# A change to a kernel

A Trainium2 kernel in raw Bass. Each change is traced through the code before it is run; then its result is given, and at the end why.

## The inputs

From the reference program:

~~~python
D_MODEL = 1024
BATCH = 1
SEQ = 1024
DEPTH = 2
HEAD_DIM = 64
BRANCH_WIDTH = D_MODEL
A_Q_HEADS = BRANCH_WIDTH // HEAD_DIM
A_KV_HEADS = 2
A_WINDOW = 128
B_Q_HEADS = BRANCH_WIDTH // HEAD_DIM
B_KV_HEADS = 4
B_PAIRS = ((128, 1), (512, 4), (2048, 16))
N_GROUPS = len(B_PAIRS)
BLOCK = 128
ROT_DIM = HEAD_DIM // 4
ROPE_THETA = 500000.0
EPS = 1e-6
N_MIXERS = 2
N_A = (DEPTH + 1) // 2
N_B = DEPTH // 2
A_COLS = (A_Q_HEADS + 2 * A_KV_HEADS) * HEAD_DIM + BRANCH_WIDTH
B_GROUP_COLS = (B_Q_HEADS + 2 * B_KV_HEADS) * HEAD_DIM
B_COLS = N_GROUPS * B_GROUP_COLS + BRANCH_WIDTH
SCALE = HEAD_DIM ** -0.5
GRID_W = 64
CTX_LEN = 256
N_HEADS = 8
KV_HEADS = 2
GROUP = N_HEADS // KV_HEADS
HEAD_DIM_2 = D_MODEL // N_HEADS
Q_DIM = N_HEADS * HEAD_DIM_2
KV_DIM = KV_HEADS * HEAD_DIM_2
AXIS_DIM = HEAD_DIM_2 // 2
AXIS_PAIRS = AXIS_DIM // 2
ROPE_THETA_2 = 10000.0
Q_BLOCK = 128
ATTN_SCALE = 1.0 / math.sqrt(HEAD_DIM_2)
POOL_WINDOWS = (2, 4, 8, 16)
D_FF = 2816
CONV_W = 3
def setup_inputs(seed=0):
    out = dict(first_inputs(seed))
    for name, value in second_inputs(seed + 1).items():
        if name != "x":
            out[name + "_2"] = value
    return out
def setup_inputs(seed=0):
    import zlib
    import numpy as np
    out = dict(_drawn_inputs(seed))
    spreads = {}
    factors = {'norm_a': 8.0,
     'q_gain_a': 8.0,
     'k_gain_a': 8.0,
     'sinks_a': 8.0,
     'norm_b': 8.0,
     'q_gain_b': 8.0,
     'k_gain_b': 8.0,
     'g_pre_mix_2': 30.28,
     'g_post_ffn_2': 23.6,
     'g_q_2': 64.0,
     'g_k_2': 64.0,
     'b_pool_2': 200.0,
     'pool_scale_2': 200.0,
     'conv_b_2': 200.0,
     'c_2': 2.736,
     'ctx_2': 8.0,
     'c_ctx_2': 8.0,
     'b_mod_2': 8.0,
     'g_post_mix_2': 50.023,
     'g_pre_ffn_2': 8.0,
     'w_qkv_2': 8.0,
     'w_o_2': 8.0,
     'w_pool_2': 8.0,
     'w_up_2': 2.721,
     'conv_w_2': 2.99,
     'w_down_2': 2.721}
    for name, (base, spread) in spreads.items():
        noise = np.random.default_rng([zlib.crc32(name.encode()), seed]).standard_normal(out[name].shape)
        drawn = base * np.exp(spread * noise) if base else spread * noise
        out[name] = __import__('jax').numpy.asarray(drawn.astype(out[name].dtype))
    for name, factor in factors.items():
        out[name] = (out[name] * factor).astype(out[name].dtype)
    return out
~~~

## The kernel

This version passes the check below. Parts that the changes do not touch are left out, as marked.

~~~python
from contextlib import ExitStack
import numpy as np
import concourse.bass as bass
from concourse import mybir
F32 = mybir.dt.float32
F32R = mybir.dt.float32r
ALU = mybir.AluOpType
ACT = mybir.ActivationFunctionType
AX_X = mybir.AxisListType.X
P = 128
D = 1024
KT = D // P
# ... lines 13 to 27 left out
FT = 2816 // P
DFF = 2816
class Count:
    made = []
    def __init__(self, nc, ctx, name):
        self.sem, self.base = ctx.enter_context(nc.semaphore(name)), 0
        Count.made.append(self)
    def at(self, n):
        return self.base + n
    def passed(self, n):
        self.base += n
class Core:
    def __init__(self, nc, ctx):
        self.nc, self.ctx, self.n = nc, ctx, 0
# ... lines 42 to 53 left out
        self.sums = Count(nc, ctx, "sums")
# ... lines 55 to 92 left out
        self.up_used = Count(nc, ctx, "up_used")
        self.down_hi = Count(nc, ctx, "down_hi")
        self.down_lo = Count(nc, ctx, "down_lo")
# ... lines 96 to 125 left out
        self.pooled_act = Count(nc, ctx, "pooled_act")
        self.pooled_dve = Count(nc, ctx, "pooled_dve")
        self.mixed = Count(nc, ctx, "mixed")
        self.mixed_squared = Count(nc, ctx, "mixed_squared")
        self.mixed_mean = Count(nc, ctx, "mixed_mean")
        self.mixed_rstd = Count(nc, ctx, "mixed_rstd")
        self.mixed_scaled = Count(nc, ctx, "mixed_scaled")
        self.x_next = Count(nc, ctx, "x_next")
        self.n_squared = Count(nc, ctx, "n_squared")
        self.n_mean = Count(nc, ctx, "n_mean")
        self.n_rstd = Count(nc, ctx, "n_rstd")
        self.n_rows = Count(nc, ctx, "n_rows")
        self.n_turned = Count(nc, ctx, "n_turned")
        self.n_columns = Count(nc, ctx, "n_columns")
        self.n_high = Count(nc, ctx, "n_high")
        self.n_low = Count(nc, ctx, "n_low")
        self.n_columns_dve = Count(nc, ctx, "n_columns_dve")
        self.combined = Count(nc, ctx, "combined")
        self.combined_high = Count(nc, ctx, "combined_high")
        self.combined_low = Count(nc, ctx, "combined_low")
        self.combined_low_dve = Count(nc, ctx, "combined_low_dve")
        self.weight_sums = Count(nc, ctx, "weight_sums")
        self.products = Count(nc, ctx, "products")
        self.parts_act = Count(nc, ctx, "parts_act")
        self.parts_dve = Count(nc, ctx, "parts_dve")
        self.bias_high = Count(nc, ctx, "bias_high")
        self.bias_rows = Count(nc, ctx, "bias_rows")
        self.pool_ready = Count(nc, ctx, "pool_ready")
        self.row_vectors = Count(nc, ctx, "row_vectors")
        self.post_row = Count(nc, ctx, "post_row")
        self.pre_rows = Count(nc, ctx, "pre_rows")
        self.constants = Count(nc, ctx, "constants")
        self.mod_landed0 = Count(nc, ctx, "mod_landed0")
        self.mod_landed1 = Count(nc, ctx, "mod_landed1")
        self.mod_landed2 = Count(nc, ctx, "mod_landed2")
        self.mod_used = Count(nc, ctx, "mod_used")
        self.mod_sums = Count(nc, ctx, "mod_sums")
        self.mod_turned = Count(nc, ctx, "mod_turned")
        self.mod_reduced = Count(nc, ctx, "mod_reduced")
        self.beside0 = Count(nc, ctx, "beside0")
        self.beside1 = Count(nc, ctx, "beside1")
        self.x_kept = Count(nc, ctx, "x_kept")
        self.early0 = Count(nc, ctx, "early0")
        self.early1 = Count(nc, ctx, "early1")
        self.early2 = Count(nc, ctx, "early2")
        self.early3 = Count(nc, ctx, "early3")
        self.gates0 = Count(nc, ctx, "gates0")
        self.gates1 = Count(nc, ctx, "gates1")
        self.weights_dve = Count(nc, ctx, "weights_dve")
        self.weighed = Count(nc, ctx, "weighed")
        self.earlier_pool = Count(nc, ctx, "earlier_pool")
        self.folded = Count(nc, ctx, "folded")
        self.normed = Count(nc, ctx, "normed")
        self.gated = Count(nc, ctx, "gated")
        self.values_high = Count(nc, ctx, "values_high")
        self.values_low = Count(nc, ctx, "values_low")
        self.first_query = Count(nc, ctx, "first_query")
        self.one_over = Count(nc, ctx, "one_over")
        self.unit_raw = Count(nc, ctx, "unit_raw")
        self.unit_high = Count(nc, ctx, "unit_high")
        self.gate_stored = Count(nc, ctx, "gate_stored")
    def mark(self):
        return [c.base for c in Count.made]
    def enter(self, mark):
        for c, base in zip(Count.made, mark):
            c.base = base
    def sb(self, stack, name, shape, dt=F32):
        self.n += 1
# ... lines 194 to 199 stand in the diff
    def __init__(self, core, st, w, chunk0=0, at=None):
        self.core, self.w, self.chunk0, self.cw = core, w, chunk0, w.shape[3]
        if at is None:
            self.raw = core.sb(st, "w_raw", [P, self.HALVES, KT // self.HALVES, self.cw])
            self.hi = core.sb(st, "w_hi", [P, self.RING, self.cw], F32R)
            self.lo = core.sb(st, "w_lo", [P, self.RING, self.cw], F32R)
        else:
            row, place = 4 * self.cw, core.nc.alloc_sbuf_tensor_at
            core.n += 1
            self.raw = place(f"w_raw_{core.n}", [P, self.HALVES, KT // self.HALVES, self.cw], F32, offset=at)
            self.hi = place(f"w_hi_{core.n}", [P, self.RING, self.cw], F32R, offset=at + KT * row)
            self.lo = place(f"w_lo_{core.n}", [P, self.RING, self.cw], F32R, offset=at + (KT + self.RING) * row)
    def load(self, sp, c, h):
        KH = KT // self.HALVES
        sp.dma_start(self.raw[:, h], self.w[self.chunk0 + c, :, h * KH:(h + 1) * KH, :])\
          .then_inc((self.core.raw0, self.core.raw1)[h].sem, 16)
    def split(self, pool, c, k, raws=0, highs=0):
        core, KH = self.core, KT // self.HALVES
        h, s = k // KH, k % self.RING
        if k % KH == 0:
            landed = (core.raw0, core.raw1)[h]
            pool.wait_ge(landed.sem, landed.at(raws + 16 * (c + 1)))
            pool.nop(nofuse=True)
        pool.tensor_copy(self.hi[:, s], self.raw[:, h, k % KH]).then_inc(core.high.sem, 1)
        pool.wait_ge(core.high.sem, core.high.at(highs + c * KT + k + 1))
        pool.nop(nofuse=True)
        pool.tensor_tensor(self.lo[:, s], self.raw[:, h, k % KH], self.hi[:, s].bitcast(F32), ALU.subtract)\
            .then_inc(core.split.sem, 1)
    def first_loads(self, sp):
        for h in range(self.HALVES):
            self.load(sp, 0, h)
    def split_one(self, pool, k):
        core = self.core
        pool.wait_ge(core.raw0.sem, core.raw0.at(16))
        pool.nop(nofuse=True)
        raw, hi, lo = (x.rearrange("p o n -> p (o n)") for x in
                       (self.raw[:, 0, bass.ds(k, 1)], self.hi[:, bass.ds(k, 1)], self.lo[:, bass.ds(k, 1)]))
        pool.tensor_copy(hi, raw).then_inc(core.high.sem, 1)
        pool.wait_ge(core.high.sem, core.high.at(k + 1))
        pool.nop(nofuse=True)
        pool.tensor_tensor(lo, raw, hi.bitcast(F32), ALU.subtract).then_inc(core.split.sem, 1)
    def first_splits(self, pool, done=0):
        for k in range(done, self.RING):
            self.split(pool, 0, k)
def mixer_out(core, T, unsplit, old, weights, X, modulation, context):
    nc, (t_hi, t_lo), ps = core.nc, T, core.ps
    KH, CHUNKS, RING = KT // weights.HALVES, 2, weights.RING
    EARLY = 10
    modulation.SLOTS = 2
    with ExitStack() as st:
        modulation.buffers(st)
        assert nc.sbuf_base <= context.at
        with nc.Block() as block:
            @block.sync
            def _(sp):
                modulation.load(sp, 0)
                context.load_rows(sp)
                modulation.load(sp, 1)
                for k in range(2):
# ... lines 259 to 303 left out
            def _(dve):
                def add(c):
                    cols = slice(512 * c, 512 * c + 512)
# ... lines 307 to 376 left out
    at = (i % 4) * 2 * P + i // 4
# ... lines 378 to 380 left out
        self.core, self.source = core, source
    def buffers(self, st, tiles):
        core = self.core
        self.tiles = tiles
# ... lines 385 to 392 left out
        core = self.core
# ... lines 394 to 398 left out
        core, ss, rs = self.core, self.ss[:, s:s + 1], self.rs[:, s:s + 1]
# ... lines 400 to 410 left out
        core = self.core
# ... lines 412 to 416 left out
        core = self.core
# ... lines 418 to 420 left out
def turn(core, tiles, stage, T=None, scale=None, shift=None, plain=None, ahead=None, kept=None):
# ... lines 422 to 425 left out
        tmp = core.sb(st, "columns", [P, 2, KT, P])
# ... lines 427 to 524 left out
        self.tiles = tiles
# ... lines 526 to 539 left out
class Group:
    def __init__(self, dilation, first, prev, gain, rotary, masks, drams, result=None, earlier=None, gate=None, sink=None, row_factors=None):
# ... lines 542 to 545 left out
        self.dilation, self.first, self.final = dilation, first, result is None
        self.result, self.earlier, self.gate = (None if rows is None else self.by_tiles(rows) for rows in (result, earlier, gate))
# ... lines 548 to 557 left out
    def columns(self, out, u, t):
        features = slice(2 * u, 2 * u + 2) if isinstance(u, int) else bass.ds(2 * u, 2)
# ... lines 560 to 564 left out
        self.core, self.w, self.raw = core, w, raw
# ... lines 566 to 569 left out
        core = self.core
# ... lines 571 to 574 left out
        core = self.core
# ... lines 576 to 581 left out
def mixer(core, T, w, groups, masks, columns, unit_tiles, ahead=None, by_fours=None):
# ... lines 583 to 602 left out
    with ExitStack() as st:
# ... lines 604 to 636 left out
        def pt_bank(half):
            return core.ps[:, 5 + half, :].rearrange("p (h c k) -> p h c k", h=2, c=2)
# ... lines 639 to 651 left out
        def walk(eng, step):
# ... lines 653 to 655 left out
                    def at(stage, t=t, i=i):
                        lag = LAG[stage]
                        if isinstance(i, int) and not 0 <= i - lag < ITEMS:
                            return None
                        group = cur if t >= lag else before
                        if group is None:
                            return None
                        return At(i - lag, (t - lag) % TILES, group, u if t >= lag else u - 1)
# ... lines 664 to 668 left out
            for n, group in enumerate(() if SHARED else groups):
# ... lines 670 to 690 left out
        with nc.Block() as block:
            @block.sync
            def _(sp):
                KH = KT // 2
                def load(u, h):
                    cols = slice(0, UCOLS if not SHARED or u % 2 == 0 else QUAD * HD)
                    sp.dma_start(raw[:, h * KH:(h + 1) * KH, cols], w[u, :, h * KH:(h + 1) * KH, cols]).then_inc((core.raw0, core.raw1)[h].sem, 16)
                def step(sp, at, t, i, u, more):
# ... lines 699 to 702 left out
                    if t in (0, KH) and more:
# ... lines 704 to 707 left out
                        elif has_two_more(u, more):
# ... lines 709 to 744 left out
            def _(pool):
                def split(u, k):
                    cols = slice(0, UCOLS if not SHARED or u % 2 == 0 else QUAD * HD)
# ... lines 748 to 752 left out
                def step(pool, at, t, i, u, more):
                    if more:
                        if t % (KT // 2) == 0:
                            half = (core.raw0, core.raw1)[t // (KT // 2)]
                            pool.wait_ge(half.sem, half.at(u * 16 + 32))
# ... lines 758 to 762 left out
                    elif ahead and isinstance(u, int) and u == NG * UNITS - 1 and 3 <= t < 3 + ahead.RING:
# ... lines 764 to 825 left out
            def _(pe):
# ... lines 827 to 843 left out
                def score(a):
# ... lines 845 to 847 left out
                    for h in range(QUAD):
                        rows = slice(h % 2 * HD, h % 2 * HD + HD)
# ... lines 850 to 852 left out
                def turn(a):
# ... lines 854 to 860 left out
                    elif a.g.final and not (isinstance(a.i, int) and a.i - 5 < FINAL):
# ... lines 862 to 864 left out
                def step(pe, at, t, i, u, more):
# ... lines 866 to 877 left out
                    if a:
                        pe.wait_ge(core.probs.sem, core.probs.at(4 * a.i + 4))
                        for half in range(2):
                            out = (core.probs_t_dve, core.probs_t_act)[half]
                            pe.wait_ge(out.sem, out.at(a.i + 1))
                            for n in range(2):
                                for c in a.slots:
                                    last = nc.tensor.transpose(pt_bank(half)[:, n, c], pr[:, a.par, 2 * half + n, c], core.ident[:])
# ... lines 886 to 1003 left out
            def _(dve):
# ... lines 1005 to 1015 left out
                for n, g in enumerate(groups):
# ... lines 1017 to 1134 left out
    for c, each, more in ((core.split, 1, 0), (core.high, 1, -KT), (core.acc, 1, 0), (core.acc_used_act, 1, 1), (core.sq, 1, 0),
                          (core.sums, 1, 0), (core.rstd, 1, 0), (core.rot_dve, 1, 0), (core.links_pool, 2, 0), (core.rot_pool, 2, 0), (core.scores, 1, 0), (core.least, 4, 4), (core.probs, 4, 0),
                          (core.probs_t, 2, 4), (core.probs_t_dve, 1, 1), (core.probs_t_act, 1, 1), (core.pv, 1, 2),
                          (core.heads_out, 1, 1), (core.kq_out_dve, 1, 0), (core.raw0, 2, 0), (core.raw1, 2, 0)):
# ... lines 1139 to 1166 left out
def latent_attention(core, q, columns, first, rotary, kT_hi, kT_lo, v, v_low, ahead, first_columns, columns_of_first_head):
# ... lines 1168 to 1177 left out
    with ExitStack() as st:
# ... lines 1179 to 1189 left out
        total = core.sb(st, "sums", [P, 4])
# ... lines 1191 to 1193 left out
        with nc.Block() as block:
# ... lines 1195 to 1219 left out
            def _(pe):
# ... lines 1221 to 1229 left out
                def scores(pe, n, t, h, first=False):
# ... lines 1231 to 1233 left out
                    for part, (a, b) in enumerate(PARTS):
# ... lines 1235 to 1246 left out
                def turn_probs(pe, n, h, factors_of):
                    pe.wait_ge(core.probs.sem, core.probs.at(n + 1))
                    for g in range(3):
                        for x, kt in enumerate(GROUPS[g]):
# ... lines 1251 to 1255 left out
                def out(pe, p, j, half):
                    if half == 0:
# ... lines 1258 to 1263 left out
                    for kt in HALF_KEYS[half]:
# ... lines 1265 to 1269 left out
                    if half == 1:
# ... lines 1271 to 1293 left out
                for half in range(2):
                    out(pe, p, QH2 // 2 - 1, half)
# ... lines 1296 to 1298 left out
            def _(pool):
# ... lines 1300 to 1332 left out
                def tile(pool, t, first, more):
                    for h in range(QH2):
# ... lines 1335 to 1343 left out
                        elif not more:
# ... lines 1345 to 1471 left out
class Combined:
    def __init__(self, core, base):
        self.core = core
# ... lines 1475 to 1479 left out
    def moving(self, part, q, k, pairs=slice(0, PAIRS)):
# ... lines 1481 to 1496 left out
class FeedForward:
# ... lines 1498 to 1501 left out
    def __init__(self, core, combined, base, x_at, y, w_up, w_down, conv, hidden_dram, tail):
        self.core, self.combined, self.y, self.w_up, self.w_down = core, combined, y, w_up, w_down
# ... lines 1504 to 1508 left out
        self.sums = place("up_sums", [P, 3, QUARTER], F32, base + SUMS_AT)
# ... lines 1510 to 1516 left out
        self.down_hi = [high[:, 0], high[:, 1], place("down_high_last", [P, D], F32R, base + LAST_AT)[:]]
        self.down_lo = [low[:, 0], low[:, 1], place("down_low_last", [P, D], F32R, base + LAST_AT + RKB)[:]]
        self.h_raw = place("hidden_columns", [P, 2, 512], F32, base + RAW_AT + 6 * RKB)
        high, low = (place(name, [P, 2, 512], F32R, base + LO0_AT + at * RKB) for name, at in (("hidden_high", 0), ("hidden_low", 1)))
        last = place("hidden_last", [P, 2, 512], F32R, base + LAST_AT + 2 * RKB)
        self.h_hi = [high[:, 0], high[:, 1], last[:, 0]]
        self.h_lo = [low[:, 0], low[:, 1], last[:, 1]]
        self.stored = (core.stored0, core.stored1)
        self.downs = (core.raw2, core.raw3)
    def walk(self, eng, step):
        step(eng, 0, 0)
        step(eng, 1, 1)
        with eng.Fori(1, FT // 2 - 1) as i:
            step(eng, 2 * i, 0)
            step(eng, 2 * i + 1, 1)
        step(eng, FT - 2, 0)
        step(eng, FT - 1, 1)
    def final(self, f):
        return isinstance(f, int) and f == FT - 1
# ... lines 1536 to 1543 left out
    def sync(self, sp):
        core, combined, cv, stored, final = self.core, self.combined, self.cv, self.stored, self.final
# ... lines 1546 to 1553 left out
        sp.wait_ge(core.up_lo.sem, core.up_lo.at(3 * FT))
        sp.wait_ge(core.products.sem, core.products.at(7 * (FT - 1)))
# ... lines 1556 to 1558 left out
        sp.wait_ge(core.stored0.sem, core.stored0.at(8 * FT - 16))
        sp.wait_ge(core.stored1.sem, core.stored1.at(8 * FT - 16))
        load(0, 0, 0)
        load(0, 1, 1)
        sp.wait_ge(core.hidden.sem, core.hidden.at(FT))
        sp.dma_start(self.hidden_dram[FT - 1], cv[:, 1]).then_inc(core.stored1.sem, 16)
        def down(h, f, s):
            if h == 0 and isinstance(f, int) and f == FT - 2:
                sp.wait_ge(core.stored0.sem, core.stored0.at(8 * FT))
            if h == 0 and final(f):
                sp.wait_ge(core.stored1.sem, core.stored1.at(8 * FT))
            if h == 1 or not isinstance(f, int) or f > 1:
                sp.wait_ge(core.down_lo.sem, core.down_lo.at(2 * (h * FT + f) - 2))
                load(h, f, s)
        self.walk(sp, lambda sp, f, s: down(0, f, s))
        for f in range(FT):
# ... lines 1575 to 1579 left out
        core = self.core
# ... lines 1581 to 1586 left out
        core = self.core
# ... lines 1588 to 1594 left out
        core = self.core
# ... lines 1596 to 1600 left out
    def gpsimd(self, pool):
        core = self.core
# ... lines 1603 to 1608 left out
        for f in range(FT):
# ... lines 1610 to 1613 left out
        core = self.core
# ... lines 1615 to 1622 left out
        core = self.core
# ... lines 1624 to 1632 left out
        core = self.core
# ... lines 1634 to 1637 left out
    def scalar(self, act):
        core, gate, val, cv, bank, final, high = self.core, self.gate, self.val, self.cv, self.bank, self.final, self.high
        conv, stored, downs = self.conv, self.stored, self.downs
        def split(h, f, s):
            n = h * FT + f
# ... lines 1643 to 1646 left out
            elif to < 2:
                need(act, core.up_used, FT - 1 if isinstance(f, int) and n == FT else n - 1 - h)
            act.activation(self.down_hi[to], self.down_raw[:, s], ACT.Copy).then_inc(core.down_hi.sem, 1)
            act.activation(self.h_hi[to], self.h_raw[:, s], ACT.Copy).then_inc(core.down_hi.sem, 1)
# ... lines 1651 to 1679 left out
        def down(h, f, s):
            if not final(f):
                split(h, f + 1, 1 - s)
            elif h == 0:
                split(1, 0, 0)
        for h in range(2):
            if h == 0:
                self.walk(act, lambda act, f, s: down(0, f, s))
            else:
                for f in range(FT):
# ... lines 1690 to 1697 left out
        core = self.core
# ... lines 1699 to 1703 left out
        core = self.core
# ... lines 1705 to 1717 left out
    def vector(self, dve):
        core, gate, val, cv, bank, final = self.core, self.gate, self.val, self.cv, self.bank, self.final
        conv, TOK = self.conv, TILES * P
        w0, w2 = (lambda f: conv[:, 0, bass.ds(f, 1)]), (lambda f: conv[:, 2, bass.ds(f, 1)])
        def split(h, f, s):
            n = h * FT + f
            to = self.slot(h, f, s)
            dve.wait_ge(core.down_hi.sem, core.down_hi.at(2 * n + 1))
            dve.tensor_tensor(self.down_lo[to], self.down_raw[:, s], self.down_hi[to].bitcast(F32), ALU.subtract).then_inc(core.down_lo.sem, 1)
            dve.wait_ge(core.down_hi.sem, core.down_hi.at(2 * n + 2))
            dve.tensor_tensor(self.h_lo[to], self.h_raw[:, s], self.h_hi[to].bitcast(F32), ALU.subtract).then_inc(core.down_lo.sem, 1)
# ... lines 1729 to 1764 left out
        def down(h, f, s):
            if not final(f):
                split(h, f + 1, 1 - s)
            elif h == 0:
                split(1, 0, 0)
        for h in range(2):
            if h == 0:
                self.walk(dve, lambda dve, f, s: down(0, f, s))
            else:
                for f in range(FT):
                    down(1, f, f % 2)
                    core.enter(self.tail.mark)
                    self.tail.vector_early(dve, f)
                    core.enter(self.mark)
            for b in range(1, 0 if h and self.tail.TAKES_SUMS else 8, 2):
                dve.wait_ge(core.acc.sem, core.acc.at(8 * h + b + 1))
                dve.tensor_copy(self.y[:, 4 * h + b // 2, 512:D], core.ps[:, b, :]).then_inc(core.acc_used_dve.sem, 1)
    def product(self, n, s, first, last):
        nc, (w, z, b, start, _) = self.core.nc, self.ORDER[n]
        out, again = self.bank(s, b)[:, first * P:last * P], {} if start and first == 0 else {"skip_group_check": True}
        for k in range(4):
            a_hi, a_lo = self.hi[s][:, w, k], self.lo[s][:, w, k]
            z_hi, z_lo = (self.combined.moving(part, z, k, slice(first, last)) for part in range(2))
            nc.tensor.matmul(out, a_hi, z_hi, start=(start and k == 0 and first == 0), stop=False, **again)
            nc.tensor.matmul(out, a_hi, z_lo, start=False, stop=False, **again)
            done = nc.tensor.matmul(out, a_lo, z_hi, start=False, stop=(k == 3), **again)
        return done
    def first_half(self, pe, n):
        core = self.core
        core.enter(self.mark)
        pe.wait_ge(core.up_lo.sem, core.up_lo.at(self.ORDER[n][4]))
        self.product(n, 0, 0, PAIRS // 2)
    def tensor(self, pe):
        core, nc, final = self.core, self.core.nc, self.final
        h_hi, h_lo, down_hi, down_lo = self.h_hi, self.h_lo, self.down_hi, self.down_lo
        def first_step(pe):
            for n in self.FIRST_ORDER:
                if n == 0:
                    pe.wait_ge(core.n_low.sem, core.n_low.at(-1))
                elif n == 1:
                    pe.wait_ge(core.combined_low_dve.sem, core.combined_low_dve.at(0))
                elif n == 2:
                    pe.wait_ge(core.combined_low.sem, core.combined_low.at(0))
                elif n == 3:
                    pe.wait_ge(core.parts_act.sem, core.parts_act.at(1))
                elif n == 4:
                    pe.wait_ge(core.parts_dve.sem, core.parts_dve.at(1))
                elif n == 5:
                    pe.wait_ge(core.n_low.sem, core.n_low.at(0))
                    pe.wait_ge(core.parts_act.sem, core.parts_act.at(2))
                pe.wait_ge(core.up_lo.sem, core.up_lo.at(self.ORDER[n][4]))
                self.product(n, 0, PAIRS // 2 if n in self.HALVED else 0, PAIRS).then_inc(core.products.sem, 1)
        def step(pe, f, s):
            if isinstance(f, int) and f == 0:
                return first_step(pe)
            for n, (w, z, b, start, part) in enumerate(self.ORDER):
                pe.wait_ge(core.up_lo.sem, core.up_lo.at(3 * f + part))
                if n == 0:
                    need(pe, core.parts_act, 3 * f - 3)
                elif start:
                    need(pe, core.parts_dve, 5 * f - 10 + (2, 3, 5)[b - 1])
                elif b == 1:
                    pe.wait_ge(core.parts_dve.sem, core.parts_dve.at(5 * f + 1))
                else:
                    pe.wait_ge(core.parts_act.sem, core.parts_act.at(3 * f + (1, 0, 2)[b]))
                self.product(n, s, 0, PAIRS).then_inc(core.products.sem, 1)
        self.walk(pe, step)
        for h in range(2):
            def down(pe, f, s):
                begin, end = isinstance(f, int) and f == 0, final(f)
# ... lines 1835 to 1840 stand in the diff
                        pe.wait_ge(core.parts_dve.sem, core.parts_dve.at(5 * (FT - 1 + b // 4)))
                    if begin and h == 1:
                        used = (core.acc_used_act, core.acc_used_dve)[b % 2]
                        pe.wait_ge(used.sem, used.at(b // 2 + 1))
                    out, t, cols = core.ps[:, b, :], slice((b // 2) * P, (b // 2) * P + P), slice((b % 2) * 512, (b % 2) * 512 + 512)
                    for to in (0, 2) if h == 1 and end else (s,):
                        nc.tensor.matmul(out, h_hi[to][:, t], down_hi[to][:, cols], start=begin, stop=False)
                        nc.tensor.matmul(out, h_hi[to][:, t], down_lo[to][:, cols], start=False, stop=False)
                        last = nc.tensor.matmul(out, h_lo[to][:, t], down_hi[to][:, cols], start=False, stop=(end and to == self.slot(h, f, s)))
                    if end:
                        last.then_inc(core.acc.sem, 1)
                if not end:
                    last.then_inc(core.up_used.sem, 1)
            self.walk(pe, down)
    def passed(self):
        core = self.core
        for c, n in ((core.raw0, 16 * FT), (core.up_hi, 3 * FT), (core.up_lo, 3 * FT), (core.weight_sums, 4 * FT), (core.products, 7 * FT),
                     (core.parts_act, 3 * FT), (core.parts_dve, 5 * FT), (core.gate_mid, FT), (core.gate_used, 2 * FT), (core.expo, FT),
                     (core.hidden, FT), (core.stored0, 8 * FT), (core.stored1, 8 * FT), (core.raw2, 32 * FT), (core.raw3, 32 * FT),
                     (core.down_hi, 4 * FT), (core.down_lo, 4 * FT), (core.up_used, 2 * (FT - 1) - 1), (core.acc, 16),
                     (core.acc_used_act, 4 if self.tail.TAKES_SUMS else 8), (core.acc_used_dve, 4 if self.tail.TAKES_SUMS else 8)):
            c.passed(n)
class OutWeights:
    def __init__(self, core, base, w):
        self.core, self.w = core, w
        core.n += 1
        at = core.nc.alloc_sbuf_tensor_at
        self.raw = at(f"out_raw_{core.n}", [P, 2, KT // 2, 512], F32, offset=base)
        K = RKB // 4
        self.first = at(f"out_split_first_{core.n}", [P, 2, 4, 512], F32R, offset=base + 168 * K)
        self.rest_high = at(f"out_high_rest_{core.n}", [P, 4, 512], F32R, offset=base + 140 * K)
        self.rest_low = at(f"out_low_rest_{core.n}", [P, 3, 512], F32R, offset=base + 148 * K)
        self.last_low = at(f"out_low_last_{core.n}", [P, 512], F32R, offset=base + 184 * K)
    def high(self, k):
        return self.first[:, 0, k] if k < 4 else self.rest_high[:, k - 4]
    def low(self, k):
        return self.first[:, 1, k] if k < 4 else self.rest_low[:, k - 4] if k < KT - 1 else self.last_low[:]
    def load(self, sp, c, h):
        sp.dma_start(self.raw[:, h], self.w[c, :, 4 * h:4 * h + 4, :]).then_inc((self.core.raw0, self.core.raw1)[h].sem, 16)
    def split(self, pool, c, k):
        core, n = self.core, c * KT + k
        if k % 4 == 0:
            landed = (core.raw0, core.raw1)[k // 4]
            pool.wait_ge(landed.sem, landed.at(16 * c + 16))
            pool.nop(nofuse=True)
        pool.tensor_copy(self.high(k), self.raw[:, k // 4, k % 4]).then_inc(core.high.sem, 1)
        pool.wait_ge(core.high.sem, core.high.at(n + 1))
        pool.nop(nofuse=True)
        pool.tensor_tensor(self.low(k), self.raw[:, k // 4, k % 4], self.high(k).bitcast(F32), ALU.subtract).then_inc(core.split.sem, 1)
    def first_loads(self, sp):
        for h in range(2):
            self.load(sp, 0, h)
class OutProjection:
    SLOTS = TILES + 2
    SPLIT_EARLY = KT // 2
    def __init__(self, core, base, X, kept, factor_row, scale, shift, weights, ahead):
        self.core, self.X, self.kept, self.weights, self.combined = core, X, kept, weights, ahead.combined
        self.factor_row, self.scale, self.shift, self.ahead = factor_row, scale, shift, ahead
        at, K = core.nc.alloc_sbuf_tensor_at, RKB // 4
        self.first_columns = at("out_first_columns", [P, TILES, 2, P], F32R, offset=base + 154 * K)
        self.T = at("out_columns", [P, TILES, 2, KT, P], F32R, offset=base + 48 * K)
        self.tmp = [at(f"out_normed_columns{j}", [P, 2, 2, QUARTER], F32, offset=base + K * a) for j, a in enumerate((34, 76, 90, 140))]
        self.old = [at(f"out_old_rows{m}", [P, D], F32, offset=base + K * a) for m, a in enumerate((28, 42, 48, 52, 56, 60, 64, 84))]
        self.nrows = at("out_normed_rows", [P, 2, D], F32, offset=base + RAW_AT)
        self.factor = at("out_factor", [P, D], F32, offset=base + SUMS_AT)
        stats = core.stats[:, 0:6 * TILES].rearrange("p (n m) -> p n m", m=TILES)
        self.ss, self.rs = stats[:, 0:3], stats[:, 3:5]
    def tile_at(self, i, lag):
        m = i - lag
        return m if 0 <= m < TILES else None
    def own(self, j):
        t = self.tmp[j]
        return t[:, 0, 0], t[:, 0, 1], t[:, 1, 0], t[:, 1, 1]
    def whole(self, j):
        return self.tmp[j][:].rearrange("p m h n -> p (m h n)")
    def landed(self, eng, m):
        ready = (self.core.ready0, self.core.ready1)[m % 2]
        eng.wait_ge(ready.sem, ready.at(16 * (m // 2) + 16))
    def projected(self, eng, m):
        eng.wait_ge(self.core.acc.sem, self.core.acc.at(TILES + m + 1))
    def turn_bank(self, m):
        return 6 if m == TILES - 1 else 2 if m % 2 else 4
    def first_weights_split(self, eng):
        core = self.core
# ... lines 1925 to 1928 left out
        core, weights = self.core, self.weights
# ... lines 1930 to 1952 left out
        core, rs, weights = self.core, self.rs, self.weights
# ... lines 1954 to 1971 left out
    def scalar(self, act):
        core, X, T, ps = self.core, self.X, self.T, self.core.ps
        columns = X[:].rearrange("p m (k t) -> p k m t", t=P)
# ... lines 1975 to 2006 left out
        def high(m):
# ... lines 2008 to 2012 left out
            elif m >= 4:
# ... lines 2014 to 2055 left out
        for part in range(2):
            combined_high(3, part)
    def vector(self, dve):
        core, X, T, rs, ps = self.core, self.X, self.T, self.rs, self.core.ps
        columns = X[:].rearrange("p m (k t) -> p k m t", t=P)
        for n, k in enumerate((*range(1, KT), 0)):
# ... lines 2062 to 2123 left out
        for part in range(2):
# ... lines 2125 to 2129 left out
        for part in range(2):
            combined(3, part)
        combined_low(2, 1)
        for part in range(2):
            combined_low(3, part)
    def tensor(self, pe):
        core, nc, ps, T, weights = self.core, self.core.nc, self.core.ps, self.T, self.weights
# ... lines 2137 to 2198 left out
        core, n = self.core, TILES
# ... lines 2200 to 2208 left out
class Final:
    TAKES_SUMS = True
    def __init__(self, core, base, X, kept, factor_row, out):
        self.core, self.X, self.kept, self.factor_row, self.out = core, X, kept, factor_row, out
        at = core.nc.alloc_sbuf_tensor_at
# ... lines 2214 to 2217 left out
    def sync_early(self, sp, f):
        core = self.core
# ... lines 2220 to 2224 left out
        if f >= FT - EARLY:
            self.store(sp, f - (FT - EARLY))
    def store(self, sp, m):
        core = self.core
        sp.wait_ge(core.x_new.sem, core.x_new.at(m + 1))
        sp.dma_start(self.out[0, m * P:(m + 1) * P, :], self.X[:, m]).then_inc(core.loads.sem, 16)
    def sync(self, sp):
        core = self.core
# ... lines 2233 to 2235 left out
        for half in range(2):
            cols = slice(512 * half, 512 * half + 512)
            sp.wait_ge(core.x_new.sem, core.x_new.at(TILES + half))
# ... lines 2239 to 2244 left out
        core = self.core
# ... lines 2246 to 2265 left out
        core, rs = self.core, self.rs
# ... lines 2267 to 2276 left out
        core, y = self.core, self.X[:, m]
# ... lines 2278 to 2287 left out
    def vector(self, dve):
        core, X = self.core, self.X
        dve.wait_ge(core.ready1.sem, core.ready1.at(16 * (TILES - EARLY)))
        for m in range(EARLY, TILES):
# ... lines 2292 to 2295 left out
            for cols in (slice(0, D),) if m < TILES - 1 else (slice(0, 512), slice(512, D)):
# ... lines 2297 to 2301 left out
        core, n = self.core, TILES
# ... lines 2303 to 2305 left out
def opening(core, I, T, X, vec, vcol, nsink, c_row, row_factors, modulation, gate_rows, unit, columns_at):
    nc, (t_hi, t_lo) = core.nc, T
    KH, CHUNKS = KT // 2, 2
    arrived = (core.raw2, core.raw3, core.early0, core.early1, core.early2, core.early3, core.gates0, core.gates1)
    with ExitStack() as st:
        core.sb(st, "w_first_units", [P, 3, KT, UCOLS])
        columns = nc.alloc_sbuf_tensor_at("x_columns", [P, KT, TILES * P], F32, offset=columns_at)
# ... lines 2313 to 2318 left out
        modulation.sums = core.sb(st, "mod_sums", [P, 2, modulation.blocks])
# ... lines 2320 to 2322 left out
        sums = core.sb(st, "row_sums", [P, TILES])
        gain = vcol("norm_a")
        with nc.Block() as block:
# ... lines 2326 to 2361 left out
            def _(pool):
# ... lines 2363 to 2391 left out
                for k in range(KT):
                    if k % KH == 0:
                        half = (core.raw0, core.raw1)[k // KH]
                        pool.wait_ge(half.sem, half.at(32))
# ... lines 2396 to 2465 left out
class Modulation:
    SLOTS = 3
    def __init__(self, core, w, first, blocks, rows, outs, bias, both=0):
        self.core, self.w, self.first, self.blocks, self.both = core, w, first, blocks, both
# ... lines 2470 to 2474 left out
        self.sums = self.core.sb(st, "mod_sums", [P, len(self.rows), self.blocks])
# ... lines 2476 to 2478 left out
        core = self.core
        if q >= self.SLOTS:
            sp.wait_ge(core.mod_sums.sem, core.mod_sums.at(self.before(2 * (q - self.SLOTS + 1))))
        at = self.first + 2 * q
        sp.dma_start(self.raw[:, q % self.SLOTS], self.w[at:at + 2].rearrange("b p n -> p b n")).then_inc(self.landed[q % self.SLOTS].sem, 16)
    def products(self, dve, a, b):
        core = self.core
# ... lines 2486 to 2496 left out
    def shift(self, dve):
        core = self.core
        dve.wait_ge(core.mod_sums.sem, core.mod_sums.at(self.before(self.blocks)))
        for v, out in enumerate(self.outs):
            n = self.both if v else self.blocks
            cols = slice(self.first, self.first + n)
            dve.tensor_tensor(out[:, cols], self.sums[:, v, 0:n], self.bias[:, cols], ALU.add)
    def passed(self):
        for s, c in enumerate(self.landed[:self.SLOTS]):
            c.passed(16 * len(range(s, self.pairs, self.SLOTS)))
        self.core.mod_sums.passed(self.before(self.blocks))
def out_and_gate(core, T, unsplit, old, kept, weights, w_gate, norm_row, X, modulation, gate_rows, w_unit, units):
    nc, (t_hi, t_lo), ps = core.nc, T, core.ps
    KH, EARLY = KT // 2, 16
    with ExitStack() as st:
# ... lines 2512 to 2525 left out
        def raw_landed(pool, n):
            h = (n % KT) // KH
            half = (core.raw0, core.raw1)[h]
            pool.wait_ge(half.sem, half.at(16 * (n // KT) + 16))
# ... lines 2530 to 2542 left out
        with nc.Block() as block:
# ... lines 2544 to 2589 left out
            def _(pool):
                def split(n):
# ... lines 2592 to 2594 left out
                    elif KH <= n < KT or KT + KH < n < 2 * KT:
                        pool.wait_ge(core.split_used.sem, core.split_used.at(n - KH + 1 if n < KT else n - KT + 1))
                    elif n >= 2 * KT + KH:
# ... lines 2598 to 2645 left out
            def _(dve):
                def add(c, m):
                    cols = slice(512 * c, 512 * c + 512)
# ... lines 2649 to 2675 left out
            def _(pe):
# ... lines 2677 to 2695 left out
                for k in range(KT):
# ... lines 2697 to 2702 left out
                    for m in range(TILES):
# ... lines 2704 to 2706 left out
                        elif m == TILES - 1:
# ... lines 2708 to 2758 left out
        place, at = core.nc.alloc_sbuf_tensor_at, CONTEXT_AT
        self.core, self.rows_dram, self.w, self.gain, self.scales, self.shifts, self.pre = core, rows, w, gain, scales, shifts, pre
# ... lines 2761 to 2766 left out
        self.at = at - 12 * D
# ... lines 2768 to 2771 left out
        core = self.core
# ... lines 2773 to 2780 left out
        core = self.core
# ... lines 2782 to 2785 left out
        core = self.core
# ... lines 2787 to 2791 left out
        core = self.core
# ... lines 2793 to 2799 left out
        core = self.core
# ... lines 2801 to 2806 left out
        core = self.core
# ... lines 2808 to 2810 left out
        core = self.core
# ... lines 2812 to 2818 left out
        core = self.core
# ... lines 2820 to 2825 left out
        core = self.core
# ... lines 2827 to 2831 left out
        core, made = self.core, (self.core.n_columns, self.core.n_columns_dve)[t]
# ... lines 2833 to 2835 left out
        core = self.core
# ... lines 2837 to 2840 left out
        core, n = self.core, CTX_TILES
# ... lines 2842 to 2847 left out
        self.core, self.X, self.tables, self.gain_dram = core, X, tables, gain
# ... lines 2849 to 2851 left out
        self.sums = core.sb(st, "query_sums", [P, QH2])
# ... lines 2853 to 2860 left out
        core = self.core
# ... lines 2862 to 2865 left out
        done = self.core.first_query
# ... lines 2867 to 2869 left out
        core, done = self.core, self.core.first_query
# ... lines 2871 to 2877 left out
        core, done = self.core, self.core.first_query
# ... lines 2879 to 2897 left out
        core = self.core
# ... lines 2899 to 2901 left out
class Latents:
    HIGHS = {0: range(0, 6), 1: range(6, 8), 2: range(8, 16)}
    LOWS = {0: range(0, 3), 1: range(3, 8)}
    def __init__(self, core, st, front, X, kept, w, gain_k, tables, tables_dram, kT, v, rows, lines, context, first):
        self.core, self.X, self.kept, self.w, self.gain_k_dram = core, X, kept, w, gain_k
# ... lines 2907 to 2912 left out
        self.raw = [at(f"query_weights_raw{n}", [P, 2, 512], F32, offset=place) for n, place in
                    enumerate((front, front + RKB, first.rows_at, first.rows_at + RKB))]
# ... lines 2915 to 2931 left out
    def halves(self, t):
# ... lines 2933 to 2952 left out
    def gpsimd(self, pool):
# ... lines 2954 to 2963 left out
        for t in range(ALL_TILES):
# ... lines 2965 to 2975 left out
            if t >= CTX_TILES:
                n = t - CTX_TILES
                a, b, c, sn = self.halves(t)
# ... lines 2979 to 3051 left out
    def vector(self, dve):
# ... lines 3053 to 3075 left out
        def keys_low(t):
            cols = slice(t * P, (t + 1) * P)
# ... lines 3078 to 3080 left out
        for t in range(ALL_TILES):
# ... lines 3082 to 3105 left out
            if t >= CTX_TILES:
                m = t - CTX_TILES
                a, b, c, sn = self.halves(t)
# ... lines 3109 to 3218 left out
class PoolMix:
    TAKES_SUMS = True
    def __init__(self, core, base, x_at, X, kept, rows, I, scale, shift, ahead):
# ... lines 3222 to 3224 left out
        def at(name, shape, dt, offset):
            return core.nc.alloc_sbuf_tensor_at(f"{name}_{core.n}", shape, dt, offset=base + int(offset * RKB))
# ... lines 3227 to 3233 left out
        split = [(at(f"pool_rows_high{m}", [P, D], F32R, a), at(f"pool_rows_low{m}", [P, D], F32R, b)) for m, (a, b) in enumerate(places)]
# ... lines 3235 to 3246 left out
        self.beside = [at("rows_beside_even", [P, D // 2], F32R, 46.125), at("rows_beside_odd", [P, D // 2], F32R, 38)]
# ... lines 3248 to 3271 left out
    def sync_early(self, sp, f):
# ... lines 3273 to 3293 left out
        if f == FT - 2:
# ... lines 3295 to 3300 left out
    def load_beside(self, sp, p):
# ... lines 3302 to 3310 left out
        for rows in before + after + ends:
            n = 16 if at >= 16 and ends else 8
            for half in range(2):
                to = slice(64 * half + at, 64 * half + at + n)
                sp.dma_start(self.beside[p % 2][to].bitcast(F32), rows[:, 512 * half:512 * half + 512].bitcast(F32)).then_inc(landed.sem, 16)
# ... lines 3316 to 3321 left out
    def sync(self, sp):
# ... lines 3323 to 3325 left out
        sp.wait_ge(core.down_lo.sem, core.down_lo.at(0))
# ... lines 3327 to 3402 left out
    def scalar_early(self, act, f):
# ... lines 3404 to 3427 left out
        if f == FT - 1:
            act.wait_ge(core.means_low.sem, core.means_low.at(2))
            act.wait_ge(core.bias_rows.sem, core.bias_rows.at(1))
    def scalar(self, act):
        core, X, ps = self.core, self.X, self.core.ps
        def square_sums(m):
            n = m - EARLY
            for half, ss, done in ((0, self.ss_y, core.sq), (1, self.ss_half, core.y_squared)):
                act.wait_ge(core.acc.sem, core.acc.at(2 * n + half + 1 - 8))
                self.square(act, ps[:, 2 * n + half, :], self.junk[:, 0:512], ss[:, m:m + 1], done, (n, m)[half] + 1)
# ... lines 3438 to 3531 left out
    def vector_early(self, dve, f):
        core = self.core
        if f == 0:
            halves = self.bias[:].rearrange("p (k n) -> p k n", n=P)
            dve.wait_ge(core.products.sem, core.products.at(0))
            dve.tensor_scalar(halves, core.ones[0:P // 2].unsqueeze(1).broadcast_to([P // 2, KT, P]), 0.0, None, ALU.mult).then_inc(core.pool_ready.sem, 1)
# ... lines 3538 to 3548 left out
        if f == 14:
            last = slice(P // 2, P // 2 + 1)
# ... lines 3551 to 3591 left out
    def vector(self, dve):
        core, X, ps = self.core, self.X, self.core.ps
        def weigh_sums(m):
            n = m - EARLY
            for half, done in ((0, core.sq), (1, core.y_squared)):
                cols = slice(512 * half, 512 * half + 512)
                dve.wait_ge(done.sem, done.at((n, m)[half] + 1))
                dve.tensor_tensor(X[:, m, cols], ps[:, 2 * n + half, :], self.f_post[:, cols], ALU.mult).then_inc(core.y_scaled.sem, 1)
# ... lines 3600 to 3698 left out
    def tensor(self, pe):
        core, nc, ps, H, L, B = self.core, self.core.nc, self.core.ps, self.H, self.L, self.B
        def pool_pair(p, half):
# ... lines 3702 to 3710 left out
            for b in range(4 * half, 4 * half + 4):
                g, cols = b // 2, slice(b * P, (b + 1) * P)
                out = ps[:, b // 2, (b % 2) * 2 * P:(b % 2 + 1) * 2 * P]
                own, next_to = B[:, g, 1:3], B[:, g, 0:2]
                rows = slice(64 * (b // 4), 64 * (b // 4) + self.beside_rows(p))
# ... lines 3716 to 3718 left out
                nc.tensor.matmul(ends, self.beside[p % 2][rows, (b % 4) * P:(b % 4 + 1) * P], self.E[rows, kind, g], start=False, stop=False)
# ... lines 3720 to 3722 left out
        def mix(m):
# ... lines 3724 to 3730 left out
            for half in range(2):
                bank = ps[:, 4 + half]
                nc.tensor.matmul(bank, self.one[:], self.bias[:, half * 512:half * 512 + 512], start=True, stop=False)
                for g in (2 * half, 2 * half + 1):
# ... lines 3735 to 3785 left out
def in_one_block(core, phases):
# ... lines 3787 to 3789 left out
    end = core.mark()
# ... lines 3791 to 3816 left out
    core.enter(end)
VECTORS = {}
_at = 0
for _name, _n in (("norm_a", 8), ("norm_b", 8), ("g_pre_mix", 16), ("g_post_mix", 16), ("g_pre_ffn", 16), ("g_post_ffn", 16),
                  ("b_mod", 96), ("conv0", 4 * FT), ("conv1", 4 * FT)):
# ... lines 3822 to 3826 left out
def build(nc, I, out, stop=None):
    with ExitStack() as ctx:
# ... lines 3829 to 3851 left out
        hidden_dram = nc.dram_tensor("hidden_columns", (FT, P, TILES * P), F32, kind="Internal").ap()
# ... lines 3853 to 3928 left out
        def feed_forward(i, tail):
            conv = vec[:, VECTORS[f"conv{i}"]:VECTORS[f"conv{i}"] + 4 * FT].rearrange("p (a f) -> p a f", a=4)
# ... lines 3931 to 3976 left out
def constants():
# ... lines 3978 to 3994 left out
    for g, w in enumerate((2, 4, 8, 16)):
# ... lines 3996 to 3998 left out
    one, two = slice(P, 2 * P), slice(2 * P, 3 * P)
# ... lines 4000 to 4004 left out
    for half in (0, P // 2):
        for kind, parts in enumerate((((after, 1),) * 2 + ((first, 0),) * 3, ((before, 0),) * 2 + ((after, 1),) * 2, ((before, 0),) * 2 + ((last, 1),) * 3)):
            at = half
# ... lines 4008 to 4013 left out
def laid_out(a):
# ... lines 4015 to 4019 left out
    w_up = a["w_up_2"].reshape(2, KT, P, 2, FT, P).transpose(0, 4, 2, 3, 1, 5).reshape(2, FT, P, 4, QUARTER)
    arrays = {
# ... lines 4022 to 4029 left out
        "w_up": w_up, "w_down": a["w_down_2"].reshape(2, FT, P, D),
# ... lines 4031 to 4048 left out
~~~

## The check

Each version is built for the chip and then run in the instruction-level simulator with its race detector on. The run must end, and the outputs must be finite and agree with the reference within bounds. A version can fail by a data race, a semaphore race, a deadlock, NaN or inf, wrong values, a read of memory that it has not written, or a refusal by the build. The simulator fills memory that was never written with NaN and refuses most reads of bytes that still belong to an earlier tile.

## Change 1, to the kernel above

~~~diff
--- before.py
+++ after.py
@@ -194,6 +194,11 @@
         return stack.enter_context(self.nc.sbuf_tensor(f"{name}_{self.n}", shape, dt))
 def bcast(ap, n):
     return ap.unsqueeze(2).broadcast_to([ap.shape[0], ap.shape[1], n])
+def beside(nc, lower, upper):
+    for n, (x, w) in enumerate(((0, 0), (0, 1), (1, 0))):
+        for half, (out, first, xs, ws) in ((slice(0, P // 2), lower), (slice(P // 2, P), upper)):
+            last = nc.tensor.matmul(out, xs[x][half], ws[w][half], start=(first and n == 0), stop=False, skip_group_check=True)
+    return last
 class Weights:
     RING = 4
     HALVES = 2
@@ -1835,6 +1840,14 @@
                 if h == 1 and isinstance(f, int) and f == FT - 2:
                     return
                 pe.wait_ge(core.down_lo.sem, core.down_lo.at(2 * (h * FT + f) + 2))
+                def part(b):
+                    t, cols = slice((b // 2) * P, (b // 2) * P + P), slice((b % 2) * 512, (b % 2) * 512 + 512)
+                    return core.ps[:, b, :], False, (h_hi[s][:, t], h_lo[s][:, t]), (down_hi[s][:, cols], down_lo[s][:, cols])
+                if not begin and not end:
+                    for b in range(8):
+                        last = beside(nc, part(b), part((b + 4) % 8))
+                    last.then_inc(core.up_used.sem, 1)
+                    return
                 for b in range(8):
                     if begin and h == 0 and b % 4 == 0:
                         pe.wait_ge(core.parts_act.sem, core.parts_act.at(3 * (FT - 1 + b // 4)))
~~~

### Trace

1. The diff, hunk by hunk.
   - Hunk 1 adds a module function `beside(nc, lower, upper)`. It issues six matmuls, alternating partitions 0-63 (into `lower`'s output) and 64-127 (into `upper`'s output), for the pairs (0,0), (0,1), (1,0). It returns the last matmul.
   - Hunk 2, in `FeedForward.tensor`'s `down`, adds `part(b)` and a branch for trips that are neither begin nor end. It touches PSUM banks 0-7, slot `s` of `h_hi`, `h_lo`, `down_hi`, `down_lo`, and the semaphore `up_used`. Begin and end trips keep the old loop.

2. Which trips take the new branch? `begin` is `isinstance(f, int) and f == 0`, and `final(f)` is true only for the integer FT-1 = 21. With h = 0, the branch runs for f = 1, the loop trips 2 to 19, and f = 20: 20 trips. With h = 1, f = 20 returns before it, so f = 1 to 19: 19 trips. A loop register gives False for both tests, so `not begin and not end` is an ordinary Python boolean.

3. Does the branch skip a wait that a middle trip needs? The old waits on `parts_act` and `parts_dve` sit under `if begin and h == 0 and b % 4 == 0`, and the `acc_used` waits under `if begin and h == 1`. The diff's six context lines are lines 1835 to 1840, so nothing else is hidden there. The middle trip's only wait, `core.down_lo.at(2 * (h * FT + f) + 2)`, stands before the branch. Closed.

4. Are the operands ready and in the right slot? For h = 0, f = 1, the threshold is 4: the two `down_lo` increments of item 0 and the two of item 1. VectorE increments only after waiting for `down_hi` at 2n+1 and 2n+2, so all four tensors of the item exist. The old loop uses `(s,)` in these trips, and the new branch uses `h_hi[s]`, `h_lo[s]`, `down_hi[s]`, `down_lo[s]`. Slot 2 is read only in the end trip of h = 1, which stays in the old loop. The closure `part` is called inside the same trip, so its `s` and `h` are current.

5. Is each product complete, once per bank? Call b gives `lower = part(b)` and `upper = part((b + 4) % 8)`.
   - b = 0: lower half of K into bank 0, upper half into bank 4.
   - b = 3: bank 3 and bank 7.
   - b = 4: lower into bank 4, upper into bank 0.
   - b = 7: bank 7 and bank 3.
   
   Each bank thus gets partitions 0-63 once and 64-127 once. Each operand tuple comes from the same `part` as its output: for bank 5, `t` is 256:384 and `cols` is 512:1024, as in the old loop. The pairs are high times high, high times low, low times high, which are the old three. K = 128 is merely split into two sums. Only the order of the fp32 additions changes.

6. Are shapes and positions legal? `xs[x][half]` is [64, 128], stationary. `ws[w][half]` is [64, 512], moving, in the same partitions as the stationary operand. The output is [128, 512] fp32, one whole bank. Starts 0 and 64 are legal row positions, as the Trainium skill's TensorE page allows 0/32/64/96. All operands are F32R tiles already used in matmuls here, and the pool code's `self.beside[p % 2][rows, ...]`, with rows starting at `64 * (b // 4)`, also feeds F32R slices starting at partition 64. No refusal follows.

7. Accumulation bits: `part` returns False as `first`, so every new matmul has `start=False`. The f = 0 trip, a full-K matmul with `start=begin`, opens each of the eight banks over 128 partitions and 512 columns and sets all their bits. Later halves add. No new `start=True` can erase a partial sum. The end trip closes with `stop=True` in the old loop. `skip_group_check=True` is a keyword that `product` already passes.

8. Can two row tiles write one bank at once? The PSUM page warns that different row tiles may not write the same bank simultaneously. Write L for the lower tile and U for the upper. The issue order is L0 U4 L0 U4 L0 U4, L1 U5 (three times), L2 U6, L3 U7, then L4 U0. Neighbours always differ in bank.
   - The nearest same-bank crossing is U4 of call 0 against L4 of call 4. Between them stand calls 1 to 3, each with three N = 512 streams on the upper tile.
   - The TensorE page states that matmuls start and end in program order. L4 cannot start before the last U7 has started. U7 uses the same rows as U4, U5 and U6, so the calls U4, U5 and U6 have streamed by then.
   - U0 of call 4 against L0 of call 0 has the same distance on the lower tile.

   Only LDWEIGHTS may be pulled ahead, and that does not write PSUM.

9. The seams: call 7 ends with L7 U3, and the next trip opens with L0 U4. Bank 0 was last written by U0 in call 4, bank 4 by L4 in call 4; calls 5 to 7 lie between. From f = 0, the last full matmul writes bank 7, and then L0 U4 follow. A full matmul uses all rows, so it shares rows with either half. Into the end trip, L7 U3 is followed by a full matmul on bank 0. No adjacent pair meets in one bank. Whether a detector demands more than queue order between separated row tiles is not printed; the skill's ordering statement closes the hardware hazard.

10. Semaphore tally: the branch attaches `up_used` once, to the final U3. The old code attached once per non-end trip. h = 0 gives 1 + 20 = 21, and h = 1 gives 1 + 19 = 20, so 41 in total. `passed` has `2 * (FT - 1) - 1` = 41. The old `then_inc` after the b loop is not also reached, since the branch returns.

11. Does that increment release the buffers too early? `act.activation(self.down_hi[to], ...)` follows a `need` on `up_used`. The lower-tile matmul just before U3 also reads slot `s`. Matmuls complete in program order across row tiles, and the TensorE page calls a single increment on the last tile sound. L7's reads are therefore over when the count rises.

12. Names: the module function `beside` does not meet `self.beside`, which is an attribute. `part` inside `down` is local to it; the loop variable `part` of `step` belongs to another function.

13. Weighing: bank coverage, sums, waits, counts and operand positions all close. The riskiest access is the cross-tile write to one bank, for example U4 and then L4. It is held apart by `part((b + 4) % 8)` together with the in-order start and completion of matmuls. The remaining doubt is a detector that treats separated row tiles as unordered. The forecast is that the version passes.

Verdict before the run: it passes the check (chance of passing: 77 in 100).

### Result

The version failed with a data race.

~~~text
PsumBankConflict: PSUM bank conflict (core 0): PE WRITE(ps) and the earlier PE WRITE(ps) both use PSUM bank 4, partitions 0-31, and nothing orders them: the earlier instruction is PE instruction #12563 and engine PE is only synchronized with PE instructions through #12533. PSUM collision: two Tensor Engine matmuls from different row tiles (stationary operands at SBUF partitions 64 and 0, tiling mode 64x128) write the same PSUM bank quadrant (partitions 0-127 and 0-127) without ordering. The PE array runs different row tiles of one tiling mode concurrently; on trn2 this is NRT error 1004 (PSUM_COLLISION) at 4 or more fp32 columns per matmul and silently wrong sums at 1-2 columns.
Prior Instruction I-28845 :  PE Matmult out=[dt.float32@ps_set+2048:[[4096, 128], [1, 512]]] in=[dt.float32r@down_high_98_19914_set+132096:[[2048, 64], [1, 512]], dt.float32r@hidden_low_98_19920_set+66304:[[1024, 64], [1, 128]]] start_tensor_calc=False stop_tensor_calc=False tile_size=(64, 128) tile_position=(64, 0) 
Current Instruction I-28864 :  PE Matmult out=[dt.float32@ps_set+2048:[[4096, 128], [1, 512]]] in=[dt.float32r@down_high_98_19914_set+1024:[[2048, 64], [1, 512]], dt.float32r@hidden_high_98_19919_set+768:[[1024, 64], [1, 128]]] start_tensor_calc=False stop_tensor_calc=False tile_size=(64, 128) tile_position=(0, 0) 
~~~

## Trying a fix

The message names two row-tile writes to PSUM bank 4 in one trip: #12563, on partitions 64-127, is the third upper matmul of call `b = 0`; I-28864, on partitions 0-63, is the first lower matmul of call 4. Nineteen instructions separate them, and PE is synchronized only through #12533. `part((b + 4) % 8)` gives every bank to the other row tile four calls later, and queue order does not order row tiles; the added loop has no wait. The same crossing runs from calls 4-7 into calls 0-3 of the next trip. A repair must make PE wait for call b-4's completion before call b. Completion counts on even calls and waits before odd calls supply this across both seams. Reordering banks cannot, since each needs both halves. `up_used` stays untouched because ScalarE consumes it.

~~~diff
--- before.py
+++ after.py
@@ -92,4 +92,5 @@
         self.up_lo = Count(nc, ctx, "up_lo")
         self.up_used = Count(nc, ctx, "up_used")
+        self.row_tiles = Count(nc, ctx, "row_tiles")
         self.down_hi = Count(nc, ctx, "down_hi")
         self.down_lo = Count(nc, ctx, "down_lo")
@@ -1846,5 +1847,9 @@
                 if not begin and not end:
                     for b in range(8):
+                        if b % 2 == 1:
+                            pe.wait_ge(core.row_tiles.sem, core.row_tiles.at(4 * (h * (FT - 2) + f) - 4 + b // 2))
                         last = beside(nc, part(b), part((b + 4) % 8))
+                        if b % 2 == 0:
+                            last.then_inc(core.row_tiles.sem, 1)
                     last.then_inc(core.up_used.sem, 1)
                     return
@@ -1871,5 +1876,5 @@
                      (core.parts_act, 3 * FT), (core.parts_dve, 5 * FT), (core.gate_mid, FT), (core.gate_used, 2 * FT), (core.expo, FT),
                      (core.hidden, FT), (core.stored0, 8 * FT), (core.stored1, 8 * FT), (core.raw2, 32 * FT), (core.raw3, 32 * FT),
-                     (core.down_hi, 4 * FT), (core.down_lo, 4 * FT), (core.up_used, 2 * (FT - 1) - 1), (core.acc, 16),
+                     (core.down_hi, 4 * FT), (core.down_lo, 4 * FT), (core.up_used, 2 * (FT - 1) - 1), (core.row_tiles, 4 * (2 * (FT - 2) - 1)), (core.acc, 16),
                      (core.acc_used_act, 4 if self.tail.TAKES_SUMS else 8), (core.acc_used_dve, 4 if self.tail.TAKES_SUMS else 8)):
             c.passed(n)
~~~

Before calls 1, 3, 5 and 7, PE waits for the previous trip's call 6 and this trip's calls 0, 2 and 4. In-order completion then covers every call four places back. Each threshold counts only increments already issued, so no deadlock follows. The total is 4 times 39, or 156, as `passed` now says. One more semaphore and full-array writes beside row tiles remain the risks; a semaphore limit or a second seam fault seems less likely than a pass. Chance of passing: 82 in 100.

The patched version passed the check.

The pass confirms that the counted waits order the writes of calls four apart, within a trip and across trips. It is a cure in the simulator; the patched version was not run on a chip. Before an odd call, PE waits for the call three back, and the split stays. "Nineteen instructions separate them" is off by one: the labels differ by nineteen, and eighteen matmuls lie between.

## Why change 1 failed

The rule is in the message and in the Trainium skill's PSUM page: different row tiles may not access one bank at the same time, and software must synchronise them. Before the change, every matmul of these trips used all 128 rows of the array, so no two row tiles met in a bank and queue order was enough.

Chip harm is unclear: simultaneous access is harmful, but the TensorE page measures matmuls starting and ending in program order, and eighteen of them separate this pair.

The trace in hindsight. Step 8 went wrong. It found the exact pair, "U4 of call 0 against L4 of call 4", then closed it with "L4 cannot start before the last U7 has started". That takes queue order and distance for synchronisation across row tiles, although the page it cites leaves that to software, and the branch has no wait between `b = 0` and `b = 4`.

Step 9 closed the crossings from one branch trip to the next by the same reasoning. Its claim that no adjacent pair shares a bank holds, but it is not the test. The patched version has waits that cover those seams too; no run tested the seams alone. The seams with the full-K begin and end trips got no such wait, and the check passed them. Step 13 carried the closure into its verdict, though it noted the detector as the remaining doubt.

Steps 5 and 10 hold: each bank gets each half once, and 39 branch trips with two opening trips give 41 `up_used` increments.

To carry over. When a full-K matmul is split into row tiles that later cross into each other's PSUM banks, look for a wait or an explicit drain between the two tiles' writes to each bank, across loop trips as well. Other matmuls in between do not replace that wait or drain for this check.
